# A change to a kernel

A Trainium2 kernel in Tile. Each change is traced through the code before it is run; then its result is given, and at the end why.

## The inputs

From the reference program:

~~~python
D_MODEL = 1024
BATCH = 1
SEQ = 512
DEPTH = 2
GRID_W = 64
CTX_LEN = 256
N_MIXERS = 3
N_POOL_LAYERS = len(range(0, DEPTH, N_MIXERS))
N_DIFF_LAYERS = len(range(1, DEPTH, N_MIXERS))
N_NAT_LAYERS = len(range(2, DEPTH, N_MIXERS))
D_FF = ((8 * D_MODEL // 3 + 255) // 256) * 256
N_MOD = 9
POOL_WINDOWS = (2, 4, 8, 16)
POOL_GROUPS = len(POOL_WINDOWS)
POOL_GW = D_MODEL // POOL_GROUPS
DIFF_HEADS = 8
DIFF_HD = D_MODEL // DIFF_HEADS // 2
NAT_HEADS = 16
NAT_HD = D_MODEL // NAT_HEADS
NAT_WIN_ROWS = 8
NAT_WIN_COLS = 16
ROPE_THETA = 10000.0
Q_BLOCK = 128
NORM_EPS = 1e-6
kernel_name = 'hybrid_pool_diffattn_natten_macaron_dit'
_drawn_inputs = setup_inputs
def setup_inputs(seed: int = 0) -> dict:
    key = jax.random.key(seed)
    ks = jax.random.split(key, 24)
    D = D_MODEL
    def nrm(k, shape, std):
        return jax.random.normal(k, shape, jnp.float32) * std
    return {
        'x': nrm(ks[0], (BATCH, SEQ, D), 1.0),
        'c': nrm(ks[1], (BATCH, D), 1.0),
        'ctx': nrm(ks[2], (BATCH, CTX_LEN, D), 1.0),
        'c_ctx': nrm(ks[3], (D,), 1.0),
        'ada_w': nrm(ks[4], (DEPTH, D, N_MOD * D), 0.5 * D ** -0.5),
        'ada_b': nrm(ks[5], (DEPTH, N_MOD * D), 0.01),
        'norm_g': 1.0 + nrm(ks[6], (DEPTH, 3, D), 0.1),
        'ffn_w_in': nrm(ks[7], (DEPTH, 2, D, 2 * D_FF), D ** -0.5),
        'ffn_w_out': nrm(ks[8], (DEPTH, 2, D_FF, D), D_FF ** -0.5),
        'pool_w': nrm(ks[9], (N_POOL_LAYERS, POOL_GROUPS, POOL_GW, POOL_GW), POOL_GW ** -0.5),
        'pool_scale': 1.0 + nrm(ks[10], (N_POOL_LAYERS, D), 0.1),
        'diff_w_qkv': nrm(ks[11], (N_DIFF_LAYERS, D, 3 * D), D ** -0.5),
        'diff_lam': nrm(ks[12], (N_DIFF_LAYERS, 4, DIFF_HD), 0.1),
        'diff_subln_g': 1.0 + nrm(ks[13], (N_DIFF_LAYERS, 2 * DIFF_HD), 0.1),
        'diff_w_o': nrm(ks[14], (N_DIFF_LAYERS, D, D), D ** -0.5),
        'nat_w_qkv': nrm(ks[15], (N_NAT_LAYERS, D, 3 * D), D ** -0.5),
        'nat_b_qkv': nrm(ks[16], (N_NAT_LAYERS, 3 * D), 0.01),
        'nat_rpb': nrm(ks[17], (N_NAT_LAYERS, NAT_HEADS, 2 * NAT_WIN_ROWS - 1, 2 * NAT_WIN_COLS - 1), 0.1),
        'nat_w_o': nrm(ks[18], (N_NAT_LAYERS, D, D), D ** -0.5),
        'nat_b_o': nrm(ks[19], (N_NAT_LAYERS, D), 0.01),
        'final_g': 1.0 + nrm(ks[20], (D,), 0.1),
    }
def setup_inputs(seed=0):
    import zlib
    import numpy as np
    out = dict(_drawn_inputs(seed))
    spreads = {}
    factors = {'ada_b': 3.593, 'diff_lam': 4.199, 'diff_subln_g': 2.956}
    for name, (base, spread) in spreads.items():
        noise = np.random.default_rng([zlib.crc32(name.encode()), seed]).standard_normal(out[name].shape)
        drawn = base * np.exp(spread * noise) if base else spread * noise
        out[name] = __import__('jax').numpy.asarray(drawn.astype(out[name].dtype))
    for name, factor in factors.items():
        out[name] = (out[name] * factor).astype(out[name].dtype)
    return out
~~~

## The kernel

This version passes the check below. Parts that the changes do not touch are left out, as marked.

~~~python
import math
from collections import deque
from contextlib import ExitStack
import numpy as np
import concourse.bass as bass
import concourse.tile as tile
from concourse import mybir
from concourse.masks import make_identity
from concourse._compat import with_exitstack
F32 = mybir.dt.float32
F32R = mybir.dt.float32r
AF = mybir.ActivationFunctionType
ALU = mybir.AluOpType
AX = mybir.AxisListType
PSUM = bass.MemoryType.PSUM
P = 128
D = 1024
KD = D // P
NL = 512
NC = 256
DFF = 2816
NF = DFF // P
NB = NF // 2
HEADS = 8
EPS = 1e-6
WINDOWS = (2, 4, 8, 16)
LAM_INIT = 0.8 - 0.6 * math.exp(-0.3 * 1)
PAD = 8
AHEAD = 6
RAW_AHEAD = 4
ADA_POOL = 5
WO1 = 6
class Half:
    def __init__(self, name, n, segs):
        self.name, self.n, self.segs = name, n, segs
        self.acc = None
        self.rstd = None
@with_exitstack
def dit_kernel(ctx: ExitStack, tc: tile.TileContext, a: dict, out: bass.AP):
    nc = tc.nc
    base = ctx.enter_context(tc.tile_pool(name="base", bufs=1))
    wp = ctx.enter_context(tc.tile_pool(name="wp", bufs=2))
    ident = base.tile([P, P], F32, name="ident")
    make_identity(nc, ident)
    ones = base.tile([P, P], F32, name="ones")
    nc.gpsimd.memset(ones, 1.0)
    eps_t = base.tile([P, 1], F32, name="eps_t")
    nc.gpsimd.memset(eps_t, EPS)
    xl = base.tile([P, KD, NL], F32, name="xl")
    xc = base.tile([P, KD, NC], F32, name="xc")
    H768 = [Half("a", 384, [(xl, 0, 384, 0, 0)]), Half("b", 384, [(xl, 384, 128, 0, 0), (xc, 0, 256, 1, 128)])]
    H512 = [Half("c", 256, [(xl, 0, 256, 0, 0)]), Half("d", 256, [(xl, 256, 256, 0, 0)])]
    def hn_tile(dt=F32R):
        return base.tile([P, NL + NC], dt, name="hn", tag="hn", bufs=16)
    mT = [base.tile([P, 9, KD, 2], F32, name=f"mT{l}") for l in range(2)]
    gsT = [base.tile([P, 3, KD, 2], F32, name=f"gsT{l}") for l in range(2)]
    vecT = base.tile([P, 81], F32, name="vecT")
    abT = base.tile([P, 2, 72], F32, name="abT")
    sT = base.tile([P, KD, 32], F32, name="sT")
    lam_neg = base.tile([P, 1], F32, name="lam_neg")
    subg = base.tile([P, 1], F32, name="subg")
    V_G, V_FIN, V_PS, V_SUB = 16, 64, 72, 80
    corr_cols = {}
    corr = base.tile([P, 32], F32, name="corr")
    col = 0
    for w in WINDOWS:
        left = [w / (w // 2 + t) for t in range(w // 2)]
        right = [w / (w - 1 - i) for i in range(w // 2 - 1)]
        corr_cols[w] = (col, len(left), col + len(left), len(right))
        for v in left + right:
            nc.gpsimd.memset(corr[:, col:col + 1], float(v))
            col += 1
    raw_jobs, raw_tiles, raw_left = [], {}, {}
    items, item_of, split = [], {}, {}
    state = {"raw": 0, "item": 0}
    scope = {}
    RING, RAWS = 8, {False: 3, True: 3}
    def raw_job(dma, small=False):
        raw_jobs.append((dma, small))
        raw_left[len(raw_jobs) - 1] = 0
        return len(raw_jobs) - 1
    def add_item(key, raws, fn, needs=None):
        for r in raws:
            raw_left[r] += 1
        item_of[key] = len(items)
        items.append((raws, fn, needs))
    def issue_raw(upto, must=False):
        while state["raw"] < min(upto, len(raw_jobs)):
            r = state["raw"]
            dma, small = raw_jobs[r]
            room = sum(1 for q in raw_tiles if raw_jobs[q][1] == small) < RAWS[small]
            if not room or (small and "wrs" not in scope):
                assert not must
                return
            if small:
                t = scope["wrs"].tile([P, 512], F32, name="wrs", tag="wrs", bufs=RAWS[True])
            else:
                t = wp.tile([P, 1024], F32, name="wraw", tag="wraw", bufs=RAWS[False])
# ... lines 99 to 101 left out
    def issue(upto):
        while state["item"] < min(upto, len(items)):
            n = state["item"]
            raws, fn, needs = items[n]
            if len(split) >= RING or (needs and needs not in scope):
                return
            state["item"] += 1
            issue_raw(max(raws) + 1, must=True)
            src = fn([raw_tiles[r] for r in raws])
            hi = wp.tile([P, 512], F32R, name="whi", tag="whi", bufs=RING)
            lo = wp.tile([P, 512], F32R, name="wlo", tag="wlo", bufs=RING)
# ... lines 113 to 115 left out
            for r in raws:
                raw_left[r] -= 1
                if raw_left[r] == 0:
                    del raw_tiles[r]
            for m in range(n + 1, min(n + 1 + RAW_AHEAD, len(items))):
                issue_raw(max(items[m][0]) + 1)
    def weights(key, keep=False, ahead=AHEAD):
        n = item_of[key]
        issue(n + 1 + ahead)
        return split[n] if keep else split.pop(n)
    def half(m):
        return lambda raws: raws[0][:, m * 512:(m + 1) * 512]
    def stemp():
        return scope["ws"].tile([P, 512], F32, name="ws", tag="ws", bufs=3)
    sums = {}
    def pre(c, which):
        def f(raws):
            g, u = raws[0], raws[1]
            g0, g1, u0, u1 = g[:, 0:512], g[:, 512:1024], u[:, 0:512], u[:, 512:1024]
            if which == "S1":
                return sums.pop((c, "S1"))
            t = stemp()
            if which == "S2":
                s1 = stemp()
                nc.gpsimd.tensor_add(s1, u0, u1)
                sums[(c, "S1")] = s1
                nc.gpsimd.tensor_sub(t, s1, g0)
                sums[(c, "S2")] = t
                return t
            if which == "S3":
                nc.gpsimd.tensor_sub(t, g0, u0)
                return t
            nc.gpsimd.tensor_sub(t, g1, sums.pop((c, "S2")))
            return t
# ... lines 150 to 154 left out
        def load(c):
            for s in range(2):
                c0 = s * DFF + c * P
                raws[(c, s)] = raw_job(lambda t, c0=c0: nc.sync.dma_start(
                    t.rearrange("p (k f) -> p k f", k=KD), w[:, :, c0:c0 + P]))
        def product(c, names):
            for n in names:
                key = ("in", l, which, c, n)
                if n[0] == "A":
                    add_item(key, [raws[(c, int(n[1]) - 1)]], half(int(n[2]) - 1))
                else:
                    add_item(key, [raws[(c, 0)], raws[(c, 1)]], pre((l, which, c), n), "ws")
        def outs(b):
            for q in range(4):
                r = raw_job(lambda t, q=q: nc.sync.dma_start(t.rearrange("p (n e) -> p n e", n=2),
                                                             wo_[:, b, :, q * 256:(q + 1) * 256]), True)
                add_item(("out", l, which, b, q), [r], half(0), "wrs")
# ... lines 172 to 189 left out
    def plan_cols(key, w, rows):
        for m in range(0, rows, 4):
            r = raw_job(lambda t, m=m: nc.sync.dma_start(
                t[:, 0:256 * min(4, rows - m)].rearrange("p (k f) -> p k f", f=256), w[:, m:min(m + 4, rows)]))
            for e in range(min(4, rows - m) // 2):
                add_item(key + (m // 2 + e,), [r], half(e))
    def plan_qk(h):
        w = a["diff_w_qkv"][0].rearrange("(k p) f -> p k f", p=P)
        for s in range(2):
            c0 = s * D + h * P
            r = raw_job(lambda t, c0=c0: nc.sync.dma_start(t.rearrange("p (k f) -> p k f", k=KD),
                                                           w[:, :, c0:c0 + P]))
            for e in range(2):
                add_item(("qk", h, s, e), [r], half(e))
    PROD = {"A11": "B11", "A12": "B21", "S2": "T2", "S3": "T3", "S1": "T1", "S4": "B22", "A22": "T4"}
    ORDER = ["A11", "A12", "S2", "S3", "S1", "S4", "A22"]
    LAST = ["A11", "A12", "S2", "S3", "A22", "S1", "S4"]
    PLAIN = ["A11", "A21", "A12", "A22"]
    Y_AT = {2: 6}
# ... lines 209 to 217 left out
        else:
            plan_cols(("v", m), wqkv[:, :, 2 * D + m * 256:2 * D + (m + 1) * 256], KD)
    wo_rows = a["diff_w_o"][0].rearrange("(k p) f -> p k f", p=P)
    for s in range(4):
        plan_cols(("wo1", s), wo_rows[:, 0:WO1, s * 256:(s + 1) * 256], WO1)
    for s in range(4):
        plan_cols(("wo2", s), wo_rows[:, WO1:HEADS, s * 256:(s + 1) * 256], HEADS - WO1)
    plan_ffn(1, 1)
    bg = deque()
    def drain(n):
        for _ in range(n):
            if bg:
                bg.popleft()()
    def drain_all():
        while bg:
            bg.popleft()()
    ada_list = [(0, v) for v in (2, 4, 3, 5, 7, 6, 8)] + [(1, v) for v in (1, 0, 2, 4, 3, 5, 7, 6, 8)]
    ada_state = {"dma": 0, "mm": 0}
    def derive_gs(l, i, ks):
        g0 = V_G + (l * 3 + i) * KD
        for cond in range(2):
            nc.vector.scalar_tensor_tensor(gsT[l][:, i, ks, cond], mT[l][:, 3 * i + 1, ks, cond], 1.0,
                                           vecT[:, g0:g0 + KD][:, ks], op0=ALU.add, op1=ALU.mult)
    def derive(l, v):
        m = mT[l]
        if v in (1, 4, 7):
            derive_gs(l, v // 3, slice(0, KD))
        elif v in (2, 8):
            nc.vector.tensor_scalar_mul(m[:, v], m[:, v], 0.5)
        elif v == 5 and l == 0:
            for cond in range(2):
                nc.vector.tensor_mul(m[:, v, :, cond], m[:, v, :, cond], vecT[:, V_PS:V_PS + KD])
    def ada_finish(l, v, ev, bank):
        tr = bank("ada_tr")
        for t in range(2):
            nc.tensor.transpose(tr[:, t * P:(t + 1) * P], ev[:, t * P:(t + 1) * P], ident)
        for t in range(2):
            src = tr[:, t * P:(t + 1) * P].rearrange("p (j x) -> p j x", x=32)[:, :, 0:2]
            dst = mT[l][:, v].rearrange("p (j t) c -> p t j c", t=2)[:, t]
            b = abT[:, l, v * KD:(v + 1) * KD].rearrange("p (j t) -> p t j", t=2)[:, t]
            nc.vector.tensor_tensor(dst, src, b.unsqueeze(2).to_broadcast([P, 4, 2]), op=ALU.add)
        derive(l, v)
    class Ada:
        def __init__(self, fp, bank):
            self.fp, self.bank = fp, bank
            self.ps = None
            self.raw = {}
            self.pending = None
            self.total = len(ada_list) * KD
        def load(self, upto):
            while ada_state["dma"] < min(upto, self.total):
                n = ada_state["dma"]
                l, v = ada_list[n // KD]
                k = n % KD
                t = self.fp.tile([P, D], F32, name="araw", tag="araw", bufs=2)
                nc.sync.dma_start(t, a["ada_w"][l, k * P:(k + 1) * P, v * D:(v + 1) * D])
                self.raw[n] = t
                ada_state["dma"] += 1
        def tick(self, count):
            for _ in range(count):
                n = ada_state["mm"]
                if n >= self.total:
                    self.flush()
                    break
                self.load(n + 2)
                k = n % KD
                if k == 0:
                    self.ps = self.bank("ada_ps")
                raw = self.raw.pop(n)
                for j in range(4):
                    nc.tensor.matmul(self.ps[32 * j:32 * (j + 1), 0:256], sT[:, k, :], raw[:, j * 256:(j + 1) * 256],
                                     start=(k == 0), stop=(k == KD - 1), tile_position=(0, 32 * j))
                ada_state["mm"] += 1
                self.load(n + 3)
                if k == 1:
                    self.flush()
                if k == KD - 1:
                    ev = tmp(self.fp)
                    nc.vector.tensor_copy(ev[:, 0:256], self.ps[:, 0:256])
                    self.pending = (n // KD, ev)
        def require(self, l, *vs):
            for v in vs:
                n = ada_list.index((l, v))
                while ada_state["mm"] < (n + 1) * KD:
                    self.tick(1)
                if self.pending is not None and self.pending[0] == n:
                    self.flush()
        def align(self):
            while ada_state["mm"] % KD:
                self.tick(1)
            self.flush()
        def flush(self):
            if self.pending is not None:
                m, ev = self.pending
                self.pending = None
                ada_finish(*ada_list[m], ev, self.bank)
    def tmp(pool, dt=F32):
        return pool.tile([P, 384], dt, name="tmp", tag="tmp", bufs=10)
    def squares(h, k, dst):
        for x, c0, n, _, off in h.segs:
            nc.scalar.activation(dst[:, off:off + n], x[:, k, c0:c0 + n], AF.Square)
    def norm_square(pool, h, k, eng):
        if k == 0:
            h.acc = [base.tile([P, 384], F32, name="acc", tag="acc", bufs=2)[:, :h.n]]
            squares(h, k, h.acc[0])
        else:
            dst = tmp(pool)[:, :h.n]
            squares(h, k, dst)
            if k == KD - 1:
                h.acc.append(dst)
            else:
                eng.tensor_add(h.acc[0], h.acc[0], dst)
    def rstd_of(pool, st, nb, count):
        rs = pool.tile([P, 8], F32, name="rs", tag="rs", bufs=2)[:, :nb]
        nc.scalar.activation(rs, st, AF.Sqrt, scale=1.0 / count, bias=eps_t)
        nc.vector.reciprocal(rs, rs)
        return rs
    def token_sums(ps, col, acc):
        for b in range(acc[0].shape[-1] // P):
            for n, t in enumerate(acc):
                nc.tensor.matmul(ps[:, col + b:col + b + 1], t[:, b * P:(b + 1) * P], ones[:, 0:1],
                                 start=(n == 0), stop=(n == len(acc) - 1))
    def diagonal(diag, rs, nb):
        nc.vector.tensor_mul(diag[:, 0:nb * P].rearrange("p (b n) -> p b n", n=P),
                             ident.unsqueeze(1).to_broadcast([P, nb, P]),
                             rs.unsqueeze(2).to_broadcast([P, nb, P]))
    def spread(diag, ps, nb):
        nc.tensor.matmul(ps[:, 0:nb * P], ones, diag[:, 0:nb * P], start=True, stop=True)
    def stat_steps(pool, bank, h, keep=True):
        nb = h.n // P
        st_ = {}
        def sums():
            st_["ps"] = bank("st")
            token_sums(st_["ps"], 400, h.acc)
            rs = rstd_of(pool, st_["ps"][:, 400:400 + nb], nb, D)
            st_["diag"] = tmp(pool)
            diagonal(st_["diag"], rs, nb)
        def out_():
            ps = st_["ps"]
            spread(st_["diag"], ps, nb)
            h.rstd = ps[:, 0:h.n]
            if keep:
                t = tmp(pool)[:, :h.n]
                nc.scalar.copy(t, h.rstd)
                h.rstd = t
        return sums, out_
    def norm_stat(pool, bank, h, keep=True):
        for f in stat_steps(pool, bank, h, keep):
            f()
    def scaled(pool, h, k, l, i, dst):
        for x, c0, n, cond, off in h.segs:
            nc.vector.scalar_tensor_tensor(dst[:, off:off + n], x[:, k, c0:c0 + n], gsT[l][:, i, k, cond:cond + 1],
                                           h.rstd[:, off:off + n], op0=ALU.mult, op1=ALU.mult)
    def modulated(pool, h, k, l, i, t):
        scaled(pool, h, k, l, i, t)
        for _, _, n, cond, off in h.segs:
            nc.scalar.activation(t[:, off:off + n], t[:, off:off + n], AF.Identity,
                                 bias=mT[l][:, 3 * i, k, cond:cond + 1])
    def split_into(dst, src, eng=None):
        nc.scalar.copy(dst[0], src)
        (eng or nc.vector).tensor_sub(dst[1], src, dst[0].bitcast(F32))
    def direct(pool, h, k, l, i, place, t=None):
        t = tmp(pool)[:, :h.n] if t is None else t
        scaled(pool, h, k, l, i, t)
        for seg in h.segs:
            _, _, n, cond, off = seg
            shifted(place(seg), t[:, off:off + n], mT[l][:, 3 * i, k, cond:cond + 1])
    def shifted(dst, t, sh):
        nc.scalar.activation(dst[0], t, AF.Identity, bias=sh)
        nc.vector.scalar_tensor_tensor(dst[1], t, sh, dst[0].bitcast(F32), op0=ALU.add, op1=ALU.subtract)
    def mm3(ps, whi, wlo, hi, lo, start, stop):
        nc.tensor.matmul(ps, whi, hi, start=start, stop=False)
        nc.tensor.matmul(ps, whi, lo, start=False, stop=False)
        nc.tensor.matmul(ps, wlo, hi, start=False, stop=stop)
    class FFN:
        def __init__(self, l, which, halves, fp, bank, ada=None, rate=0, spare=()):
            self.l, self.which, self.halves = l, which, halves
            self.n = halves[0].n
            self.fp, self.bank, self.ada, self.rate = fp, bank, ada, rate
            self.i = 0 if which == 0 else 2
            self.gate_v = 2 if which == 0 else 8
            self.h, self.forms, self.acc = {}, {}, {}
            self.whole, self.pair, self.spare = {}, {}, list(spare)
        def form_tiles(self, j, names):
            for pair, own in ((("B11", "B21"), True), (("B22", "T3"), True), (("T1", "T2"), False)):
                if pair[0] not in names:
                    continue
                for part in range(2):
                    if own:
                        t = hn_tile()
                    else:
                        t = self.fp.tile([P, NL + NC], F32R, name="hn2", tag="hn2", bufs=12)
                    for m, f in enumerate(pair):
                        self.forms.setdefault((f, j), []).append(t[:, m * 384:m * 384 + self.n])
            if "T4" in names:
                if j % 2 == 0:
                    self.t4 = [self.fp.tile([P, NL + NC], F32R, name="hn2", tag="hn2", bufs=12) for _ in range(2)]
                self.forms[("T4", j)] = [t[:, (j % 2) * 384:(j % 2) * 384 + self.n] for t in self.t4]
        def first_half(self, k):
# ... lines 417 to 422 left out
            if j == 3:
                if self.spare:
                    self.whole[k] = self.spare.pop(0)
                elif k < 4:
                    self.whole[k] = base.tile([P, 384], F32, name="acc", tag="acc", bufs=2)[:, :self.n]
# ... lines 428 to 431 left out
        def pair_mod(self, j, pool=None):
            fp, (ha, hb), l, i = self.fp, self.halves, self.l, self.i
            t = (pool or fp).tile([P, 792], F32, name="h_hi", tag="h_hi", bufs=2)
            b12, b22 = t[:, 0:self.n], t[:, 396:396 + self.n]
            modulated(fp, hb, j, l, i, b12)
            modulated(fp, hb, j + 4, l, i, b22)
            if j not in self.whole:
                for k in (j, j + 4):
                    self.whole[k] = tmp(fp)[:, :self.n]
                    modulated(fp, ha, k, l, i, self.whole[k])
            self.pair[j] = (b12, b22)
        def pair_first(self, j, plain=False):
            F = self.forms
# ... lines 445 to 457 left out
        def pair_rest(self, j):
            t2, t21 = self.whole.pop(j), self.whole.pop(j + 4)
            nc.gpsimd.tensor_sub(t21, t2, t21)
            split_into(self.forms[("T2", j)], t2)
            split_into(self.forms[("T4", j)], t21)
        def ps_tile(self):
            return self.bank("prod")[:, :self.n]
        def product(self, c, name, ps=None, ks=range(4)):
            ps = self.ps_tile() if ps is None else ps
            key = ("in", self.l, self.which, c, name)
            hi, lo = [t.rearrange("p (k f) -> p k f", k=4) for t in weights(key, keep=ks[-1] != 3)]
            for j in ks:
                bh, bl = self.forms[(PROD[name], j)]
                mm3(ps, hi[:, j, :], lo[:, j, :], bh, bl, j == 0, j == 3)
            return ps
        def use(self, c, name, ps):
            A = self.acc.setdefault(c, {})
            fp = self.fp
            if name == "A11":
                A["t"] = tmp(fp)[:, :self.n]
                nc.scalar.copy(A["t"], ps)
            elif name == "A12":
                A["s"] = tmp(fp)[:, :self.n]
                nc.vector.tensor_add(A["s"], ps, A["t"])
                nc.scalar.activation(A["s"], A["s"], AF.Silu)
            elif name == "S2":
                nc.vector.tensor_add(A["t"], ps, A["t"])
            elif name == "S3":
                A["U3"] = tmp(fp)[:, :self.n]
                nc.vector.tensor_add(A["U3"], ps, A["t"])
            elif name == "S1":
                A["v"] = tmp(fp)[:, :self.n]
                nc.vector.tensor_add(A["t"], ps, A["t"])
                nc.vector.tensor_add(A["v"], ps, A["U3"])
            elif name == "S4":
                nc.vector.tensor_add(A["t"], ps, A["t"])
                nc.scalar.activation(A["t"], A["t"], AF.Silu)
                if "u" in A:
                    self.hidden(c, 1, A["v"], A["t"])
            else:
                A["u"] = tmp(fp)[:, :self.n] if c == NF - 1 else A["U3"]
                nc.vector.tensor_sub(A["u"], A["U3"], ps)
                self.h[c] = self.hidden_tiles()
                self.hidden(c, 0, A["u"], A["s"])
                if "v" in A:
                    self.hidden(c, 1, A["v"], A["t"])
                    del self.acc[c]
        def hidden_tiles(self):
            return [self.fp.tile([P, 792], F32R, name=nm, tag=nm, bufs=2) for nm in ("h_hi", "h_lo")]
        def hidden(self, c, m, up, gate):
            nc.vector.tensor_mul(up, up, gate)
            split_into([t[:, m * self.n:(m + 1) * self.n] for t in self.h[c]], up)
        def run(self, c, names):
            for n in names:
                self.use(c, n, self.product(c, n))
        def y_k(self, b, k, m):
            h = self.halves[m]
            hi, lo = [t.rearrange("p (n e) -> p n e", n=2)
                      for t in weights(("out", self.l, self.which, b, k // 2), keep=True)]
            ps = self.bank("y")[:, :self.n]
            es = slice((k % 2) * P, (k % 2 + 1) * P)
            cols = slice(m * self.n, (m + 1) * self.n)
            for n in range(2):
                hh, hl = self.h[2 * b + n]
                mm3(ps, hi[:, n, es], lo[:, n, es], hh[:, cols], hl[:, cols], n == 0, n == 1)
            for x, c0, n, cond, off in h.segs:
                nc.vector.scalar_tensor_tensor(x[:, k, c0:c0 + n], ps[:, off:off + n],
                                               mT[self.l][:, self.gate_v, k, cond:cond + 1],
                                               x[:, k, c0:c0 + n], op0=ALU.mult, op1=ALU.add)
        def y(self, b):
            if self.ada is not None:
                self.ada.require(self.l, self.gate_v)
            for k in range(KD):
                for m in range(2):
                    self.y_k(b, k, m)
                if k % 2 == 1:
                    split.pop(item_of[("out", self.l, self.which, b, k // 2)])
                if k % 3 == 2:
                    self.tick()
            for n in range(2):
                del self.h[2 * b + n]
        def tick(self, n=1):
            if self.ada is not None:
                self.ada.tick(n)
        def first(self, lead):
            W = {(c, n): [t.rearrange("p (k f) -> p k f", k=4)
                          for t in weights(("in", self.l, self.which, c, n), keep=True)]
                 for c in range(2) for n in PLAIN}
            part = [(c, s) for c in range(2) for s in ("A1", "A2")]
            def block(pss, n, form, j, start, stop):
                for c, s in part:
                    hi, lo = W[(c, s + n)]
                    mm3(pss[(c, s)], hi[:, j, :], lo[:, j, :], *self.forms[(form, j)], start, stop)
            one = {q: self.ps_tile() for q in part}
            for j in range(4):
                block(one, "1", "B11", j, j == 0, j == 3)
            sums, out_ = lead()
            sums()
            kept = {}
            for q in part:
                kept[q] = tmp(self.fp)[:, :self.n]
                nc.scalar.copy(kept[q], one[q])
            two = {q: self.ps_tile() for q in part}
            for j in range(4):
                block(two, "2", "B21", j, j == 0, j == 3)
                if j == 0:
                    out_()
                    self.pair_mod(0)
                if j == 1:
                    self.pair_mod(1)
            three = {q: self.ps_tile() for q in part}
            for j in range(4):
                self.pair_first(j)
                block(three, "1", "T1", j, j == 0, False)
                block(three, "2", "B22", j, False, j == 3)
                if j < 2:
                    self.pair_mod(j + 2)
                self.pair_rest(j)
            for c in range(2):
                for n in PLAIN:
                    split.pop(item_of[("in", self.l, self.which, c, n)])
            for c in range(2):
                self.h[c] = self.hidden_tiles()
                for m, pss in ((0, two), (1, three)):
                    g, u = [tmp(self.fp)[:, :self.n] for _ in range(2)]
                    nc.vector.tensor_add(g, pss[(c, "A1")], kept[(c, "A1")])
                    nc.scalar.activation(g, g, AF.Silu)
                    nc.vector.tensor_add(u, pss[(c, "A2")], kept[(c, "A2")])
                    self.hidden(c, m, u, g)
        def middle(self):
            for c in range(2, NF):
                order = ORDER if c < NF - 1 else LAST
                at_ = Y_AT.get(c, 4)
                self.run(c, order[:at_])
                self.tick()
                if c % 2 == 0:
                    self.y(c // 2 - 1)
                self.run(c, order[at_:])
                self.tick(self.rate)
            if self.ada is not None:
                self.ada.align()
        def finish(self, each, steps):
            for m, h in enumerate(self.halves):
                for k in range(KD):
                    self.y_k(NB - 1, k, m)
                    each(h, k, m)
                    if m == 1 and k % 2 == 1:
                        split.pop(item_of[("out", self.l, self.which, NB - 1, k // 2)])
                    if m == 1 and k == 2:
                        sums, out_ = steps()
                        sums()
                    if m == 1 and k == 4:
                        out_()
                    if m == 1 and k > 4:
                        drain(2)
    def make_bank(pool, bufs=8):
        def bank(name):
            return pool.tile([P, 512], F32, name=name, tag="b", bufs=bufs)
        return bank
    stage_ps = ctx.enter_context(ExitStack())
    bank = make_bank(stage_ps.enter_context(tc.tile_pool(name="psA", bufs=1, space=PSUM)))
    stage = ctx.enter_context(ExitStack())
    fp1 = stage.enter_context(tc.tile_pool(name="fp1", bufs=1))
    class Both:
        second = None
        LATE = ("h_hi", "h_lo", "wrs", "araw")
        def tile(self, shape, dt, name, tag, bufs):
            return (self.second if tag in self.LATE else fp1).tile(shape, dt, name=name, tag=tag, bufs=bufs)
    fp = Both()
    f0 = FFN(0, 0, H768, fp, bank)
    scope["ws"] = fp
    with tc.tile_pool(name="st", bufs=1) as st:
        vec = st.tile([P, P], F32, name="vec")
        ab = st.tile([72, 2, P], F32, name="ab")
        nc.scalar.dma_start(vec[0:8], a["c"].rearrange("o (k p) -> (o k) p", p=P))
        nc.scalar.dma_start(vec[8:16], a["c_ctx"].rearrange("(k p) -> k p", p=P))
        nc.scalar.dma_start(vec[16:64], a["norm_g"].rearrange("l i (k p) -> (l i k) p", p=P))
        nc.scalar.dma_start(vec[64:72], a["final_g"].rearrange("(k p) -> k p", p=P))
        nc.scalar.dma_start(vec[72:80], a["pool_scale"].rearrange("o (k p) -> (o k) p", p=P))
        nc.scalar.dma_start(vec[80:81], a["diff_subln_g"])
        lamt = st.tile([P, 4, 64], F32, name="lamt")
        def st_tile():
            return st.tile([P, D], F32, name="str", tag="str", bufs=4)
        def x_load(t):
            src = a["ctx"][0, (t - 4) * P:(t - 3) * P] if t >= 4 else a["x"][0, t * P:(t + 1) * P]
            r = [fp.tile([P, NL + NC], F32, name="hn2", tag="hn2", bufs=12)[:, 0:512] for _ in range(2)]
            for hf in range(2):
                nc.sync.dma_start(r[hf], src[:, hf * 512:(hf + 1) * 512])
            return r
        def x_turn(t, r):
            dst = xc if t >= 4 else xl
            c0 = (t - 4 if t >= 4 else t) * P
            for hf in range(2):
                tp = bank("tp").rearrange("p (k n) -> p k n", k=4)
                for kk in range(4):
                    nc.tensor.transpose(tp[:, kk, :], r[hf][:, kk * P:(kk + 1) * P], ident)
                nc.vector.tensor_copy(dst[:, hf * 4:hf * 4 + 4, c0:c0 + P], tp)
        ada_src = a["ada_w"][0].rearrange("(k p) (c j e) -> p k c j e", p=P, j=4, e=P)
        def ada_load(j, r):
            t = st_tile()
            for kk in range(2):
                nc.sync.dma_start(t.rearrange("p (k c e) -> p k c e", k=2, c=4)[:, kk], ada_src[:, 2 * r + kk, 0:4, j, :])
            return t
# ... lines 661 to 671 left out
        def more():
            if coming:
                pend.append(ada_load(*coming.pop(0)))
# ... lines 675 to 683 left out
        def ada_sum(j):
            ps = bank("ada_ps")
            for r in range(4):
                t = pend.pop(0).rearrange("p (k c e) -> p k c e", k=2, c=4)
                for kk in range(2):
                    k = 2 * r + kk
                    for m in range(4):
                        nc.tensor.matmul(ps[32 * m:32 * (m + 1), 0:P], sT[:, k, :], t[:, kk, m, :],
                                         start=(k == 0), stop=(k == KD - 1), tile_position=(0, 32 * m))
                more()
            return ps
        def ada_use(j, ps):
            ev = tmp(fp)
            nc.vector.tensor_copy(ev[:, 0:P], ps[:, 0:P])
            tr = bank("ada_tr")
            nc.tensor.transpose(tr[:, 0:P], ev[:, 0:P], ident)
            trv = tr[:, 0:P].rearrange("p (m x) -> p m x", x=32)
            ks = slice(j, j + 5, 4)
            for n, v in enumerate((0, 1)):
                b = abT[:, 0, v * KD:(v + 1) * KD][:, ks]
                nc.vector.tensor_tensor(mT[0][:, v, ks, :], trv[:, 2 * n:2 * n + 2, 0:2],
                                        b.unsqueeze(2).to_broadcast([P, 2, 2]), op=ALU.add)
            derive_gs(0, 0, ks)
            f0.pair_mod(j, st)
        for h in H768:
            norm_stat(fp, bank, h)
        ada_use(0, ada_sum(0))
        issue(7)
        for j in range(4):
            f0.pair_first(j, plain=True)
            f0.pair_rest(j)
            ps = ada_sum(j + 1) if j < 3 else None
            if j == 0:
                pss = {n: f0.ps_tile() for n in ORDER}
            for n in ORDER:
                f0.product(0, n, pss[n], [j])
            if j < 3:
                ada_use(j + 1, ps)
        nc.sync.dma_start(lamt.rearrange("p r e -> p (r e)"),
                          a["diff_lam"].rearrange("o r e -> o (r e)").to_broadcast([P, 256]))
        lt = st.tile([P, 2, 64], F32, name="lt")
        ls = st.tile([P, 2], F32, name="ls")
        for j in range(2):
            nc.vector.tensor_mul(lt[:, j, :], lamt[:, 2 * j, :], lamt[:, 2 * j + 1, :])
        nc.vector.reduce_sum(ls, lt, axis=AX.X)
        le = st.tile([P, 2], F32, name="le")
        nc.scalar.activation(le, ls, AF.Exp)
        nc.vector.tensor_sub(lam_neg, le[:, 1:2], le[:, 0:1])
        nc.vector.tensor_scalar_add(lam_neg, lam_neg, -LAM_INIT)
    fp2 = stage.enter_context(tc.tile_pool(name="fp2", bufs=1))
    fp.second = fp2
    scope["wrs"] = fp
    ada = Ada(fp, bank)
    f0.ada, f0.rate = ada, 1
    for n in ORDER:
        f0.use(0, n, pss[n])
    for n in ORDER:
        f0.run(1, [n])
        ada.tick(1)
    f0.middle()
    ada.require(0, 4, 3, 5)
    def each_square(h, k, m):
        norm_square(fp, h, k, nc.gpsimd if k < 6 else nc.vector)
    f0.finish(each_square, lambda: stat_steps(fp, bank, H768[0]))
    last = stat_steps(fp, bank, H768[1])
    last[0]()
    ada.tick(4)
    last[1]()
    L0, C0, WID = PAD, PAD + NL + PAD, PAD + NL + PAD + NC + PAD
    sets = [(0, L0, NL, 0), (1, C0, NC, NL)]
    adds = [0]
    dT = {}
    def pool_diff(k):
        w = WINDOWS[k // 2]
        hp = fp.tile([P, 792], F32, name="hp", tag="h_hi", bufs=2)
        for z in (0, PAD + NL, C0 + NC):
            nc.gpsimd.memset(hp[:, z:z + PAD], 0.0)
        for h in H768:
            t = tmp(fp)
            scaled(fp, h, k, 0, 1, t)
            for x, c0, n, cond, off in h.segs:
                o = (C0 if cond else L0) + c0
                nc.scalar.activation(hp[:, o:o + n], t[:, off:off + n], AF.Identity,
                                     bias=mT[0][:, 3, k, cond:cond + 1])
        cur, width, step = hp, WID, 1
        while step < w:
            nxt_ = fp.tile([P, 792], F32, name="pa", tag="h_lo", bufs=2)
            width -= step
            eng = nc.gpsimd if adds[0] % 3 != 2 else nc.vector
            adds[0] += 1
            eng.tensor_add(nxt_[:, :width], cur[:, 0:width], cur[:, step:step + width])
            cur, step = nxt_, step * 2
        c0, nl, c1, nr = corr_cols[w]
        dT[k] = [hn_tile(), hn_tile()]
        for _, o, n, d0 in sets:
            s = cur[:, o - w // 2:o - w // 2 + n]
            nc.vector.tensor_mul(s[:, 0:nl], s[:, 0:nl], corr[:, c0:c0 + nl])
            if nr:
                nc.vector.tensor_mul(s[:, n - nr:n], s[:, n - nr:n], corr[:, c1:c1 + nr])
            h = hp[:, o:o + n]
            nc.vector.scalar_tensor_tensor(h, s, 1.0 / w, h, op0=ALU.mult, op1=ALU.subtract)
            split_into([t[:, d0:d0 + n] for t in dT[k]], h)
    def pool_mm(gi):
        ws = [[t.rearrange("p (m e) -> p m e", m=2) for t in weights(("pool", gi))]]
        hi, lo = ws[0]
        for eh in range(2):
            k = 2 * gi + eh
            es = slice(eh * P, (eh + 1) * P)
            for cond, o, n, d0 in sets:
                x = xc if cond else xl
                ps = bank("yp")[:, :n]
                for cc in range(2):
                    dh, dl = [t[:, d0:d0 + n] for t in dT[2 * gi + cc]]
                    mm3(ps, hi[:, cc, es], lo[:, cc, es], dh, dl, cc == 0, cc == 1)
                nc.vector.scalar_tensor_tensor(x[:, k, :], ps, mT[0][:, 5, k, cond:cond + 1], x[:, k, :],
                                               op0=ALU.mult, op1=ALU.add)
            for h in H768:
                norm_square(fp, h, k, nc.vector)
        for k in (2 * gi, 2 * gi + 1):
            del dT[k]
    for k in range(2):
        pool_diff(k)
    for gi in range(4):
        if gi < 3:
            pool_diff(2 * gi + 2)
            pool_diff(2 * gi + 3)
        ada.tick(ADA_POOL)
        pool_mm(gi)
    ada.require(0, 7, 6)
    def lead(f, m, keep=True, queue=True):
        sums, out_ = stat_steps(f.fp, f.bank, f.halves[m], keep)
        def out_queue():
            out_()
            if m == 0 and queue:
                for k in range(KD):
                    bg.append(lambda k=k: f.first_half(k))
        return sums, out_queue
    f1 = FFN(0, 1, H768, fp, bank, ada, 1)
    for f in lead(f1, 0):
        f()
    drain_all()
    f1.first(lambda: lead(f1, 1))
    f1.middle()
    ada.require(1, 1, 0)
    f2 = FFN(1, 0, H768, fp, bank, ada, 1)
    f1.finish(each_square, lambda: lead(f2, 0))
    drain_all()
    f2.first(lambda: lead(f2, 1))
    f2.middle()
    ada.require(1, 4, 3, 5, 7, 6, 8)
    ada.flush()
    hn = {}
    def att_half(pool, h, k):
        if k not in hn:
            hn[k] = (hn_tile(), hn_tile())
        def place(seg):
            _, c0, n, cond, _ = seg
            o = c0 + (NL if cond else 0)
            return [t[:, o:o + n] for t in hn[k]]
        direct(pool, h, k, 1, 1, place)
    def lead_att():
        sums, out_ = stat_steps(fp, bank, H768[0])
        def out_queue():
            out_()
            for k in range(KD):
                bg.append(lambda k=k: att_half(fp, H768[0], k))
        return sums, out_queue
    f2.finish(each_square, lead_att)
    drain_all()
    scope.clear()
    stage.close()
    stage = ctx.enter_context(ExitStack())
    apool = stage.enter_context(tc.tile_pool(name="ap", bufs=1))
    class Alias:
        def tile(self, shape, dt, name, tag, bufs):
            if tag == "tmp":
                return apool.tile([P, NL], dt, name=name, tag="rot", bufs=3)[:, 0:384]
            return apool.tile(shape, dt, name=name, tag=tag, bufs=bufs)
    ap = Alias()
    cos_t = apool.tile([P, NL], F32, name="cos_t")
    sin_t = apool.tile([P, NL], F32, name="sin_t")
    nc.sync.dma_start(cos_t, a["rope_cos"])
    nc.sync.dma_start(sin_t, a["rope_sin"])
    on2 = apool.tile([P, 4, NL], F32, name="on2")
    on1 = xc.rearrange("p k n -> p (k n)").rearrange("p (h n) -> p h n", n=NL)
    z0 = apool.tile([P, 4 * HEADS], F32, name="z0")
    osum = apool.tile([P, 4 * HEADS], F32, name="osum")
    def on(h):
        return on1[:, h, :] if h < 4 else on2[:, h - 4, :]
    swap = [i ^ 16 for i in range(32)]
    NK = NL + NC
    NKT = NK // P
    LO_, HI_ = slice(0, 64), slice(64, 128)
    def rope(ps):
        qs = ap.tile([P, NL], F32, name="qs", tag="rot", bufs=3)
        t2 = ap.tile([P, NL], F32, name="t2", tag="rot", bufs=3)
        t1 = ap.tile([P, NL], F32, name="t1", tag="rot", bufs=3)
        nc.scalar.copy(qs, ps)
        nc.vector.tensor_mul(t1, ps, cos_t)
        nc.vector.stream_shuffle(t2, qs, swap)
        nc.gpsimd.tensor_mul(t2, t2, sin_t)
        nc.gpsimd.tensor_add(t1, t1, t2)
        return t1
    def proj(ps, h, s, cols, keep=False):
        for e in range(2):
            hi, lo = [t.rearrange("p (k f) -> p k f", k=4) for t in weights(("qk", h, s, e), keep)]
            for kk in range(4):
                k = 4 * e + kk
                mm3(ps, hi[:, kk, :], lo[:, kk, :], hn[k][0][:, cols], hn[k][1][:, cols], k == 0, k == KD - 1)
    def k_split(kt, src, cols):
        k0, k1 = kt
        nc.scalar.copy(k0[LO_, cols], src[LO_])
        nc.scalar.copy(k1[HI_, cols], src[HI_])
        nc.vector.tensor_sub(k0[HI_, cols], src[LO_], k0[LO_, cols].bitcast(F32))
        nc.vector.tensor_sub(k1[LO_, cols], src[HI_], k1[HI_, cols].bitcast(F32))
    qkt = {}
    def piece_q(h):
        qt = [ap.tile([P, NL], F32R, name=f"q{n}", tag=f"q{n}", bufs=2) for n in range(3)]
        kt = [ap.tile([P, NK], F32R, name=f"k{n}", tag=f"k{n}", bufs=2) for n in range(2)]
# ... lines 903 to 913 left out
    def piece_k(h):
        ps = bank("pj")
        proj(ps, h, 1, slice(0, NL), keep=True)
        k_split(qkt[h][1], rope(ps), slice(0, NL))
    def piece_kc(h):
        ps = bank("pj")[:, :NC]
        proj(ps, h, 1, slice(NL, NK))
        k_split(qkt[h][1], ps, slice(NL, NK))
    vt = {}
    def piece_v(p, t):
        if p not in vt:
            vt[p] = (ap.tile([P, NKT, 256], F32R, name="v_hi", tag="v_hi", bufs=1),
                     ap.tile([P, NKT, 256], F32R, name="v_lo", tag="v_lo", bufs=1))
# ... lines 927 to 937 left out
    def score(s, j):
# ... lines 939 to 943 left out
        sc = pp.tile([P, 2, 512], F32, name="sc", tag="sc", bufs=2)
# ... lines 945 to 949 left out
        mx = ap.tile([P, 1], F32, name="mx", tag="mx", bufs=4)
        nc.vector.reduce_max(mx, sc[:, :, 0:384], axis=AX.XY)
        nc.vector.tensor_scalar_mul(mx, mx, -0.125)
        p = ap.tile([P, NK], F32, name="p", tag=f"p{j}", bufs=3 - 2 * j)
        z = z0[:, s:s + 1] if j == 0 else ap.tile([P, 1], F32, name="z1", tag="z1", bufs=2)
# ... lines 955 to 957 left out
    def combine(s):
        p0, z0_ = soft.pop((s, 0))
        p1, z1_ = soft.pop((s, 1))
        r = ap.tile([P, 1], F32, name="r", tag="r", bufs=2)
        nc.vector.reciprocal(r, z1_)
        nc.vector.scalar_tensor_tensor(r, r, lam_neg, z0_, op0=ALU.mult, op1=ALU.mult)
        nc.vector.scalar_tensor_tensor(p0, p1, r, p0, op0=ALU.mult, op1=ALU.add)
        soft[s] = p0
    aT = {}
    def transpose(s, half):
        qt = s % 4
        if qt % 2 == 0 and half == 0:
            aT["hi"] = ap.tile([P, NKT, 256], F32R, name="aT_hi", tag="aT_hi", bufs=1)
            aT["lo"] = ap.tile([P, NKT, 256], F32R, name="aT_lo", tag="aT_lo", bufs=1)
# ... lines 972 to 980 left out
    def pv(h, qh):
        vh, vl = vt[h // 2]
        es = slice((h % 2) * P, (h % 2 + 1) * P)
        ps = bank("pv")[:, :256]
        for kt in range(NKT):
            mm3(ps, vh[:, kt, es], vl[:, kt, es], aT["hi"][:, kt, :], aT["lo"][:, kt, :], kt == 0, kt == NKT - 1)
        nc.scalar.copy(on(h)[:, qh * 256:(qh + 1) * 256], ps)
    def sub_sum(h):
        sq = ap.tile([P, NL], F32, name="osq", tag="rot", bufs=3)
        nc.scalar.activation(sq, on(h), AF.Square)
        ps = bank("osum")
        for b in range(4):
            nc.tensor.matmul(ps[:, b:b + 1], sq[:, b * P:(b + 1) * P], ones[:, 0:1], start=True, stop=True)
        nc.vector.tensor_copy(osum[:, 4 * h:4 * h + 4], ps[:, 0:4])
    def sub_rstd(ha, hb):
        s = slice(4 * ha, 4 * hb)
        nc.vector.tensor_mul(z0[:, s], z0[:, s], z0[:, s])
        nc.vector.tensor_scalar_mul(z0[:, s], z0[:, s], EPS * P)
        nc.vector.tensor_add(osum[:, s], osum[:, s], z0[:, s])
        nc.scalar.activation(osum[:, s], osum[:, s], AF.Sqrt, scale=1.0 / P)
        nc.vector.reciprocal(osum[:, s], osum[:, s])
    def sub_norm(h):
        ps = bank("orstd")
        dg = ap.tile([P, NL], F32, name="diag", tag="rot", bufs=3)
        diagonal(dg, osum[:, 4 * h:4 * h + 4], 4)
        spread(dg, ps, 4)
        nc.vector.scalar_tensor_tensor(on(h), on(h), subg, ps, op0=ALU.mult, op1=ALU.mult)
    ot = {}
    def sub_split(h):
        ot[h] = [hn_tile()[:, :NL], hn_tile()[:, :NL]]
        split_into(ot[h], on(h))
    def add_o(ps, k, c0, n):
        nc.vector.scalar_tensor_tensor(xl[:, k, c0:c0 + n], ps, mT[1][:, 5, k, 0:1], xl[:, k, c0:c0 + n],
                                       op0=ALU.mult, op1=ALU.add)
    def o_block(ps, key, heads, k, cols, keep):
        es = slice((k % 2) * P, (k % 2 + 1) * P)
        for n, h in enumerate(heads):
            hi, lo = [t[:, (n % 2) * 256:(n % 2 + 1) * 256][:, es]
                      for t in weights((key, k // 2, n // 2), keep=keep or n % 2 == 0)]
            mm3(ps, hi, lo, ot[h][0][:, cols], ot[h][1][:, cols], n == 0, n == len(heads) - 1)
    def piece_wo1(k):
        ps = bank("yo")
        o_block(ps, "wo1", range(WO1), k, slice(0, NL), k % 2 == 0)
        add_o(ps, k, 0, NL)
    before, after = {}, {}
    def at(d, s, f, *args):
        d.setdefault(s, []).append(lambda: f(*args))
# ... lines 1028 to 1060 left out
    pp = stage_ps.enter_context(tc.tile_pool(name="psB", bufs=1, space=PSUM))
# ... lines 1062 to 1067 left out
    for s in range(4 * HEADS + 3):
# ... lines 1069 to 1080 left out
        for f in before.get(s, []):
            f()
        if 0 <= u < 4 * HEADS and u % 2 == 1:
            pv(u // 4, (u % 4) // 2)
        for f in after.get(s, []):
# ... lines 1086 to 1093 left out
    for m, h in enumerate(H512):
        c0 = h.segs[0][1]
        for k in range(KD):
# ... lines 1097 to 1099 left out
            norm_square(ap, h, k, nc.vector)
            if m == 1 and k == 3:
                steps = lead(f3, 0, keep=False)
                steps[0]()
            if m == 1 and k == 6:
                steps[1]()
            if m == 1 and k > 6:
                drain(2)
    for s in range(4):
# ... lines 1109 to 1113 left out
    fp = stage.enter_context(tc.tile_pool(name="fpC", bufs=1))
    bank = make_bank(stage.enter_context(tc.tile_pool(name="psC", bufs=1, space=PSUM)))
    scope["ws"] = scope["wrs"] = fp
    f3.fp, f3.bank = fp, bank
    def lead_c():
        norm_stat(fp, bank, H512[0])
        return lead(f3, 1)
# ... lines 1121 to 1124 left out
    def final_k(g, k):
# ... lines 1126 to 1130 left out
        for b in range(2):
# ... lines 1132 to 1134 left out
            nc.tensor.transpose(dst[:, (k % 4) * P:(k % 4 + 1) * P], t[:, b * P:(b + 1) * P], ident)
            if k % 4 == 3 and g is H512[0]:
                o = hn_tile(F32)[:, 0:512]
                nc.scalar.copy(o, dst)
                fin[g.name][(b, k // 4)] = o
    def final_out(g):
# ... lines 1141 to 1143 left out
        for half in range(2):
            for b in range(2):
                o = hn_tile(F32)[:, 0:512]
                src = fin[g.name][(b, half)]
                if g is H512[0]:
                    nc.gpsimd.tensor_mul(o, src, rs[:, b:b + 1].to_broadcast([P, 512]))
                elif b == 0:
# ... lines 1151 to 1154 left out
    def each(h, k, m):
        norm_square(fp, h, k, nc.gpsimd if k < 6 else nc.vector)
        if k >= 2:
            final_k(h, k - 2)
        if k == KD - 1:
            final_k(h, k - 1)
            final_k(h, k)
    f3.finish(each, lambda: (lambda: final_out(H512[0]), lambda: None))
    final_out(H512[1])
_INS = ['x', 'c', 'ctx', 'c_ctx', 'ada_w', 'ada_b', 'norm_g', 'ffn_w_in', 'ffn_w_out', 'pool_w', 'pool_scale',
        'diff_w_qkv', 'diff_lam', 'diff_subln_g', 'diff_w_o', 'final_g']
def _rope_tables():
    t = np.arange(NL)
    inv = (np.float32(10000.0) ** (-np.arange(0, 32, 2, dtype=np.float32) / np.float32(32))).astype(np.float32)
    row = (t // 64).astype(np.float32)[:, None] * inv
    colm = (t % 64).astype(np.float32)[:, None] * inv
    cos = np.empty((P, NL), np.float32)
    sin = np.empty((P, NL), np.float32)
# ... lines 1173 to 1178 left out
def _arrays(inputs):
    arrays = {n: np.ascontiguousarray(inputs[n]) for n in _INS}
    arrays["rope_cos"], arrays["rope_sin"] = _rope_tables()
    return arrays
def kernel(**inputs):
# ... lines 1184 to 1187 left out
    for name, arr in _arrays(inputs).items():
        arrays[f"in_{name}"] = arr
        aps[name] = nc.dram_tensor(f"in_{name}", arr.shape, mybir.dt.from_np(arr.dtype), kind="ExternalInput").ap()
    out = nc.dram_tensor("out_0", (1, NL, D), F32, kind="ExternalOutput").ap()
# ... lines 1192 to 1196 left out
~~~

## The check

Each version is built for the chip and then run in the instruction-level simulator with its race detector on. The run must end, and the outputs must be finite and agree with the reference within bounds. A version can fail by a data race, a semaphore race, a deadlock, NaN or inf, wrong values, a read of memory that it has not written, or a refusal by the build. The simulator fills memory that was never written with NaN and refuses most reads of bytes that still belong to an earlier tile. Tile gives a tile its slot at its first write; tiles of one tag take their slots in the order in which the code first writes them, while other ready work may be reordered; a deadlock over slots is found when the kernel is built.

## Change 1, to the kernel above

~~~diff
--- before.py
+++ after.py
@@ -29,6 +29,7 @@
 AHEAD = 6
 RAW_AHEAD = 4
 ADA_POOL = 5
+UNTIL = (5, 8, 11, 16)
 WO1 = 6
 class Half:
     def __init__(self, name, n, segs):
@@ -263,7 +264,7 @@
             self.ps = None
             self.raw = {}
             self.pending = None
-            self.total = len(ada_list) * KD
+            self.total = self.limit = len(ada_list) * KD
         def load(self, upto):
             while ada_state["dma"] < min(upto, self.total):
                 n = ada_state["dma"]
@@ -276,7 +277,7 @@
         def tick(self, count):
             for _ in range(count):
                 n = ada_state["mm"]
-                if n >= self.total:
+                if n >= self.limit:
                     self.flush()
                     break
                 self.load(n + 2)
@@ -295,17 +296,8 @@
                     ev = tmp(self.fp)
                     nc.vector.tensor_copy(ev[:, 0:256], self.ps[:, 0:256])
                     self.pending = (n // KD, ev)
-        def require(self, l, *vs):
-            for v in vs:
-                n = ada_list.index((l, v))
-                while ada_state["mm"] < (n + 1) * KD:
-                    self.tick(1)
-                if self.pending is not None and self.pending[0] == n:
-                    self.flush()
-        def align(self):
-            while ada_state["mm"] % KD:
-                self.tick(1)
-            self.flush()
+        def until(self, n):
+            self.limit = n * KD
         def flush(self):
             if self.pending is not None:
                 m, ev = self.pending
@@ -525,8 +517,6 @@
                                                mT[self.l][:, self.gate_v, k, cond:cond + 1],
                                                x[:, k, c0:c0 + n], op0=ALU.mult, op1=ALU.add)
         def y(self, b):
-            if self.ada is not None:
-                self.ada.require(self.l, self.gate_v)
             for k in range(KD):
                 for m in range(2):
                     self.y_k(b, k, m)
@@ -595,7 +585,9 @@
                 self.run(c, order[at_:])
                 self.tick(self.rate)
             if self.ada is not None:
-                self.ada.align()
+                while ada_state["mm"] < self.ada.limit:
+                    self.tick()
+                self.ada.flush()
         def finish(self, each, steps):
             for m, h in enumerate(self.halves):
                 for k in range(KD):
@@ -735,18 +727,19 @@
     scope["wrs"] = fp
     ada = Ada(fp, bank)
     f0.ada, f0.rate = ada, 1
+    ada.until(UNTIL[0])
     for n in ORDER:
         f0.use(0, n, pss[n])
     for n in ORDER:
         f0.run(1, [n])
         ada.tick(1)
     f0.middle()
-    ada.require(0, 4, 3, 5)
     def each_square(h, k, m):
         norm_square(fp, h, k, nc.gpsimd if k < 6 else nc.vector)
     f0.finish(each_square, lambda: stat_steps(fp, bank, H768[0]))
     last = stat_steps(fp, bank, H768[1])
     last[0]()
+    ada.until(UNTIL[1])
     ada.tick(4)
     last[1]()
     L0, C0, WID = PAD, PAD + NL + PAD, PAD + NL + PAD + NC + PAD
@@ -809,7 +802,7 @@
             pool_diff(2 * gi + 3)
         ada.tick(ADA_POOL)
         pool_mm(gi)
-    ada.require(0, 7, 6)
+    ada.tick(UNTIL[1] * KD)
     def lead(f, m, keep=True, queue=True):
         sums, out_ = stat_steps(f.fp, f.bank, f.halves[m], keep)
         def out_queue():
@@ -823,15 +816,14 @@
         f()
     drain_all()
     f1.first(lambda: lead(f1, 1))
+    ada.until(UNTIL[2])
     f1.middle()
-    ada.require(1, 1, 0)
     f2 = FFN(1, 0, H768, fp, bank, ada, 1)
     f1.finish(each_square, lambda: lead(f2, 0))
     drain_all()
     f2.first(lambda: lead(f2, 1))
+    ada.until(UNTIL[3])
     f2.middle()
-    ada.require(1, 4, 3, 5, 7, 6, 8)
-    ada.flush()
     hn = {}
     def att_half(pool, h, k):
         if k not in hn:
~~~

### Trace

1. The diff, in order.
   - `UNTIL = (5, 8, 11, 16)`: a new constant counted in ada vectors.
   - `Ada.__init__`: adds `self.limit`, first equal to `total` (16 * 8 = 128).
   - `tick`: stops and flushes at `limit` instead of `total`.
   - `require` and `align` go; `until(n)` sets `limit = 8n`.
   - `FFN.y`: the call `self.ada.require(self.l, self.gate_v)` goes. This touches reads of `mT[l][:, 2 or 8]`.
   - `middle`: the tail becomes ticks up to `limit`, then `flush()`.
   - Driver: `until` calls are placed before f0, before `ada.tick(4)`, before `f1.middle()` and before `f2.middle()`; `require(0,4,3,5)`, `require(0,7,6)`, `require(1,1,0)`, the last `require` and `ada.flush()` go; `ada.tick(64)` comes after the pool stage.
   - No shapes, tags or pools change. The tiles affected are `araw`, `ada_ps`, `ada_tr`, `tmp`, `mT` and `gsT`.

2. The order of `ada_list`: 0 (0,2), 1 (0,4), 2 (0,3), 3 (0,5), 4 (0,7), 5 (0,6), 6 (0,8), 7 (1,1), 8 (1,0), 9 (1,2), 10 (1,4), 11 (1,3), 12 (1,5), 13 (1,7), 14 (1,6), 15 (1,8). Vector m is computed by ticks 8m to 8m+7. The last of these only copies `ps` to `ev` and sets `self.pending`. The write into `mT` is in `ada_finish`, reached only through `flush`.

3. Does the new stop in `tick` leave `load` consistent? `load(n + 2)` and `load(n + 3)` still bound by `total`. At mm = 40, rows 40 and 41 sit in `self.raw`, which is two `araw` tiles with `bufs=2`. The next tick, n = 40, finds `load(42)` already done, pops 40, multiplies, then loads 42 into the slot just read. Tile orders that write after the read. The pause holds nothing another tag needs, so this closes.

4. Do the limits cut an accumulation? They are 40, 64, 88 and 128, all multiples of 8, so `self.ps` is never left half filled at a limit. At `ada.tick(4)` it is open from n = 40 to mm = 44 and continues through the pool ticks, which the unchanged `tick(4)` and `ADA_POOL` calls imply. `start=(k == 0)` and `stop=(k == KD - 1)` stay right.

5. Do the driver phases reach their limits?
   - f0: 7 ticks after c = 1, then `middle` gives 20 * 2 plus 10 * 2 from `y`, 67 in all, so mm reaches 40 and a flush follows. Vectors 0 to 4 are done, which covers (0,4), (0,3) and (0,5) for `pool_diff` and `pool_mm`.
   - Pool stage: 40 + 4 + 4 * 5 = 64. `ada.tick(64)` finds n >= limit at once, flushes vector 7 and breaks. Vectors (0,7) and (0,6), needed by f1, are done.
   - f1: limit 88, with 24 ticks needed and 60 available. Vectors 8, 9 and 10 are done, so (1,1) and (1,0) are ready for f2.
   - f2: limit 128, with 40 needed and 60 available, and the tail flushes. Vectors (1,4) and (1,3), needed by `att_half`, are done.
   The phase ends close.

6. What stood in for the removed call in `y`? It had two effects: ticking up to the gate vector, and, when `self.pending[0] == n`, flushing it. For f1 the gate is (0,8), index 6, flushed by the end of the pool stage; for f2 it is (1,2), index 9, flushed during or at the end of `f1.middle()`. Both close. f0 has gate (0,2), index 0, and no earlier phase computes it.

7. Is (0,2) in `mT` before f0's first `y`? The tick count:
   - `ada_state["mm"]` starts at 0.
   - `for n in ORDER: f0.use(0, n, pss[n])` has no tick.
   - `for n in ORDER: f0.run(1, [n]); ada.tick(1)`: `ORDER` has 7 names, so ticks n = 0 to 6 run and mm = 7. The flush at n = 1 finds `pending` None.
   - `f0.middle()`, c = 2: `at_ = Y_AT.get(2, 4)` = 6. `self.run(2, order[:6])` has no tick. `self.tick()` runs n = 7: the matmuls with `stop=True`, mm = 8, then `ev` is filled and `self.pending = (0, ev)`. No flush, since k = 7 is not 1.
   - `c % 2 == 0`, so `self.y(0)` runs next, with pending still held.

8. Inside `y(0)`:
   - k = 0, m = 0: `y_k` issues `scalar_tensor_tensor(x[:, 0, ...], ps, mT[0][:, 2, 0, 0:1], x[:, 0, ...])`. `flush` has not been called for vector 0.
   - k = 2: `self.tick()` runs n = 8, k = 0 of vector 1; no flush.
   - k = 5: `self.tick()` runs n = 9, k = 1, and `self.flush()` calls `ada_finish(0, 2, ev, ...)`, which writes `mT[0][:, 2]` and halves it.
   So the gates for output blocks k = 0 to 5, both halves, are read before the first write. Only k = 6 and 7 see the proper value.

9. Could other code have written these bytes? `ada_use` writes `mT[0][:, v, ks, :]` for v in (0, 1) only; `ada_src[..., 0:4, j, :]` covers columns c = 0 to 3, and 4 chunks of 128 make half of a 1024-wide vector each, so exactly vectors 0 and 1. `derive_gs` writes `gsT`. The tile `mT[0]` does get its slot from these writes, but index 2 stays untouched. Lines 661 to 671 and 675 to 683 are left out and could in principle touch `mT`; nothing printed does, and the removed `require` was what delivered the value here.

10. Could the scheduler move the late write ahead? Tile records dependencies in program order, so the flush's write follows the reads as a write after read. All are VectorE instructions on one tile, and no schedule gives the reads the new value. This is a definite use of unwritten bytes, not a race.

11. Form of the failure: the bytes are SBUF never written and hold NaN in the simulator. The gate operand is therefore read unwritten at the first `y_k`; if the run went on, `xl` and `xc` would become NaN. The cause and first event is the unwritten read. NaN in an output comes later.

12. Weighing: pausing, limits, phase ends and the f1 and f2 gates all close. The f0 gate at c = 2 does not: 7 + 1 ticks leave (0,2) pending while `y(0)` reads `mT[0][:, 2, 0:6]`. This is certain on every schedule and precedes anything else. The forecast is a read of memory never written, with NaN on the way as the nearest alternative.

Verdict before the run: it reads memory that it has not written, or goes out of bounds (chance of passing: 3 in 100).

### Result

The version read memory that it had not written, or went out of bounds.

~~~text
RuntimeError: Attempt to read data for sbuf tensor mT0_72 (id: 11) accessed memory that's uninitialized
~~~

## Trying a fix

Steps 7 and 8 found this: `mT0_72` is the tile `mT[0]`, whose index 2 `y(0)` reads while vector 0 is pending. A repair must flush before the gates are read; `y` itself covers every caller. The f1 and f2 gates are already complete.

~~~diff
--- before.py
+++ after.py
@@ -518,4 +518,6 @@
                                                x[:, k, c0:c0 + n], op0=ALU.mult, op1=ALU.add)
         def y(self, b):
+            if self.ada is not None:
+                self.ada.flush()
             for k in range(KD):
                 for m in range(2):
~~~

At f0's first `y`, eight ticks have run and vector 0 is pending, so the flush writes and halves all gates before `y_k` reads them. Later calls find nothing pending or finish a vector earlier, releasing its `tmp` tile sooner. The new order of `ada_tr` among the eight PSUM slots is a small risk, since each use of it is short. The limits 40, 64, 88 and 128 supply every later phase. A pass is likely. Chance of passing: 90 in 100.

The patched version passed the check.

The pass confirms, in the simulator only since the patched version was not run on a chip, that the flush supplies f0's gates before their first read. It cures the fault and keeps `until` and the limits. It also flushes whatever else is pending: vector 3 at f0's `y(4)`, where mm = 32, gives up the wait until n = 33, and vector 13 at f2's `y(4)`, where mm = 113, gives up the wait until the tick n = 113. A single flush before `f0`'s `y(0)` would also do.

## Why change 1 failed

A read needs an earlier write in program order; the message shows a read of `mT[0]` that had none. Before the change, `self.ada.require(self.l, self.gate_v)` protected these lines: at mm = 8 its loop did nothing, and `self.pending[0] == n` with n = 0 called `flush()` before k = 0. On a chip (not run) the code would scale six blocks of the residual update by leftover SBUF bytes, so the results would be harmed.

The trace in hindsight. The forecast was right, and steps 7 and 8 decided it; both hold. Step 2's "only copies" leaves out that the last tick of a vector also issues its four matmuls, as step 7 says; the count does not change. Step 9 noted the left-out lines 661 to 671 and 675 to 683; the message settles that nothing there filled the bytes read. The patched version keeps `until` and the limits and passed, so in the simulator the pauses and phase ends raise no fault of their own.

To carry over. When a change removes a call that both advances background work and flushes its pending result, find each consumer and count whether the flush, not just the last accumulation step, comes before its first read.
